# A change to a kernel

A Trainium2 kernel in Tile. Each change is traced through the code before it is run; then its result is given, and at the end why.

## The inputs

From the reference program:

~~~python
D_MODEL = 1024
BATCH = 1
SEQ = 512
DEPTH = 1
GLA_HEADS = 4
GLA_DK = 64
GLA_DV = 128
GLA_LOWRANK = 16
GLA_TAU = 16.0
GLA_CHUNK = 64
MOBA_HEADS = 8
MOBA_DH = 64
MOBA_BLOCK = 256
MOBA_TOPK = 3
MOBA_QCHUNK = 128
REL_BUCKETS = 32
REL_MAX_DIST = 128
MEM_LEN = 256
MEM_HEADS = 4
MEM_DH = 128
N_GROUPS = 4
EXPERTS_PER_GROUP = 8
N_EXPERTS = N_GROUPS * EXPERTS_PER_GROUP
TOPK_IN_GROUP = 2
D_EXPERT = 512
MOE_BLOCK = 128
EPS = 1e-6
GLA_QK = GLA_HEADS * GLA_DK
GLA_V = GLA_HEADS * GLA_DV
MOBA_W = MOBA_HEADS * MOBA_DH
MEM_W = MEM_HEADS * MEM_DH
IN_SPLITS = (GLA_QK, GLA_QK, GLA_V, GLA_V, GLA_LOWRANK, MOBA_W, MOBA_W, MOBA_W, D_MODEL, D_MODEL)
D_IN = sum(IN_SPLITS)
SPLIT_POINTS = tuple(sum(IN_SPLITS[:i + 1]) for i in range(len(IN_SPLITS) - 1))
kernel_name = 'hybrid_gla_moba_hmoe_block'
_drawn_inputs = setup_inputs
def setup_inputs(seed: int = 0) -> dict:
    key = jax.random.key(seed)
    ks = jax.random.split(key, 26)
    f32 = jnp.float32
    L = DEPTH
    def nrm(k, shape, scale):
        return jax.random.normal(k, shape, f32) * scale
    def gain(k, shape):
        return 1.0 + 0.02 * jax.random.normal(k, shape, f32)
    return {
        'x': nrm(ks[0], (BATCH, SEQ, D_MODEL), 1.0),
        'mem': nrm(ks[1], (BATCH, MEM_LEN, D_MODEL), 1.0),
        'g_mem': gain(ks[2], (D_MODEL,)),
        'rel_bias': nrm(ks[3], (REL_BUCKETS, MOBA_HEADS), 0.5),
        'g_mix': gain(ks[4], (L, D_MODEL)),
        'w_in': nrm(ks[5], (L, D_MODEL, D_IN), D_MODEL ** -0.5),
        'w_alpha_up': nrm(ks[6], (L, GLA_LOWRANK, GLA_QK), GLA_LOWRANK ** -0.5),
        'b_alpha': nrm(ks[7], (L, GLA_QK), 0.1),
        'g_gla_head': gain(ks[8], (L, GLA_HEADS, GLA_DV)),
        'w_proj_gla': nrm(ks[9], (L, GLA_V, D_MODEL), GLA_V ** -0.5),
        'w_proj_moba': nrm(ks[10], (L, MOBA_W, D_MODEL), MOBA_W ** -0.5),
        'w_out': nrm(ks[11], (L, D_MODEL, D_MODEL), D_MODEL ** -0.5),
        'g_cross': gain(ks[12], (L, D_MODEL)),
        'w_cq': nrm(ks[13], (L, D_MODEL, MEM_W), D_MODEL ** -0.5),
        'w_ckv': nrm(ks[14], (L, D_MODEL, 2 * MEM_W), D_MODEL ** -0.5),
        'w_co': nrm(ks[15], (L, MEM_W, D_MODEL), MEM_W ** -0.5),
        'g_moe': gain(ks[16], (L, D_MODEL)),
        'w_router_group': nrm(ks[17], (L, D_MODEL, N_GROUPS), D_MODEL ** -0.5),
        'b_router_group': nrm(ks[18], (L, N_GROUPS), 0.01),
        'w_router_expert': nrm(ks[19], (L, D_MODEL, N_EXPERTS), D_MODEL ** -0.5),
        'b_router_expert': nrm(ks[20], (L, N_EXPERTS), 0.01),
        'w_exp_gate': nrm(ks[21], (L, N_EXPERTS, D_MODEL, D_EXPERT), D_MODEL ** -0.5),
        'w_exp_up': nrm(ks[22], (L, N_EXPERTS, D_MODEL, D_EXPERT), D_MODEL ** -0.5),
        'w_exp_down': nrm(ks[23], (L, N_EXPERTS, D_EXPERT, D_MODEL), D_EXPERT ** -0.5),
        'g_final': gain(ks[24], (D_MODEL,)),
    }
def setup_inputs(seed=0):
    import zlib
    import numpy as np
    out = dict(_drawn_inputs(seed))
    spreads = {}
    factors = {'g_mem': 6.391,
     'g_gla_head': 3.826,
     'g_cross': 8.0,
     'b_router_group': 22.688,
     'b_router_expert': 26.8,
     'g_final': 8.145,
     'g_moe': 8.0}
    for name, (base, spread) in spreads.items():
        noise = np.random.default_rng([zlib.crc32(name.encode()), seed]).standard_normal(out[name].shape)
        drawn = base * np.exp(spread * noise) if base else spread * noise
        out[name] = __import__('jax').numpy.asarray(drawn.astype(out[name].dtype))
    for name, factor in factors.items():
        out[name] = (out[name] * factor).astype(out[name].dtype)
    return out
~~~

## The kernel

This version passes the check below. Parts that the changes do not touch are left out, as marked.

~~~python
import math
from contextlib import ExitStack
from itertools import islice
import numpy as np
import concourse.bass as bass
import concourse.tile as tile
from concourse import mybir
from concourse._compat import with_exitstack
F32 = mybir.dt.float32
F32R = mybir.dt.float32r
BF16 = mybir.dt.bfloat16
I32 = mybir.dt.int32
U8 = mybir.dt.uint8
U32 = mybir.dt.uint32
AF = mybir.ActivationFunctionType
ALU = mybir.AluOpType
AX = mybir.AxisListType
P = 128
T = 512
NT = T // P
D = 1024
KD = D // P
NE = 32
CAP = 64
ESTR = 512
NX = (2 * T) // CAP
MASKED = -1.0e30
LOWEST = -3.0e38
EPS = 1e-6
def _t5_buckets():
    n = np.arange(256)
    nf = np.maximum(n, 1).astype(np.float32)
    large = 16 + (np.log(nf / np.float32(16)) / np.float32(math.log(8.0)) * np.float32(16)).astype(np.int32)
    large = np.minimum(large, 31)
    return np.where(n < 16, n, large)
def _shape_constants():
    p = np.arange(P)
    tri = ((p[:, None] <= p[None, :]) & (p[:, None] // 64 == p[None, :] // 64)).astype(np.float32)
    upper = (p[:, None] < p[None, :]).astype(np.float32)
    jcode = np.array([ESTR * e + s for e in range(4) for s in range(CAP)], np.float32)
    e512 = np.arange(NE, dtype=np.float32) * ESTR
    row = np.concatenate([jcode, e512, np.arange(NE, dtype=np.float32), np.arange(NX, dtype=np.float32)])
    keep = np.concatenate(
        [np.eye(P, dtype=np.float32), np.tile(row, (P, 1)), (p % CAP).astype(np.float32)[:, None]], axis=1
    )
    onehot = np.zeros((P, 256), np.float32)
    bucket = _t5_buckets()
    for u in range(256):
        onehot[bucket[255 - u], u] += 1.0
        onehot[31, u] -= 1.0
    early = np.concatenate([tri, upper, onehot], axis=1)
    return np.ascontiguousarray(keep), np.ascontiguousarray(early)
C_KEEP, C_EARLY = _shape_constants()
def bcast_rows(ap, n):
    return bass.AP(tensor=ap.tensor, offset=ap.offset, ap=[[0, P], [1, n]])
@with_exitstack
def block_kernel(ctx, tc, x, mem, g_mem, rel_bias, g_mix, w_in, w_alpha_up, b_alpha, g_gla_head, w_proj_gla,
# ... lines 58 to 61 left out
    V, S, G, PE, SY = nc.vector, nc.scalar, nc.gpsimd, nc.tensor, nc.sync
# ... lines 63 to 66 left out
    cp = ctx.enter_context(tc.tile_pool(name="cp", bufs=1))
    bp = ctx.enter_context(tc.tile_pool(name="bp", bufs=NB))
    mp = ctx.enter_context(tc.tile_pool(name="mp", bufs=MB))
    sp = ctx.enter_context(tc.tile_pool(name="sp", bufs=4))
    pp = ctx.enter_context(tc.tile_pool(name="pp", bufs=8, space=bass.MemoryType.PSUM))
    dp = ctx.enter_context(tc.tile_pool(name="dp", bufs=1, space=bass.MemoryType.DRAM))
    ctx.enter_context(tc.manual_schedule(engines=MANUAL))
    def blk(name, shape, dt=F32):
        return bp.tile([P] + list(shape), dt, tag="b", name=name)
    packed = []
    def med(name, shape, dt=F32, parts=P):
        if packed and name in ("oha", "hid"):
            return packed[0](shape)
        return mp.tile([parts] + list(shape), dt, tag="m", name=name)
    def small(name, shape, dt=F32, bufs=4):
        return sp.tile([P] + list(shape), dt, tag=f"s_{name}", name=name, bufs=bufs)
    def ps(name, shape, parts=P):
        return pp.tile([parts] + list(shape), F32, tag="p", name=name)
    def cut(b):
        at = [0]
        def take(shape, dt=F32):
            size = math.prod(shape) * mybir.dt.size(dt) // 4
            o, at[0] = at[0], at[0] + size
            ap = b[:, o:at[0]]
            if dt != F32:
                ap = ap.bitcast(dt)
            return ap.rearrange("p (a b) -> p a b", b=shape[-1]) if len(shape) > 1 else ap
        return take
    def rows2(name, n, w=T, dt=F32):
        per = 1024 // w
        b = [blk(f"{name}{i}", [per, w], dt) for i in range(-(-n // per))]
        return [b[k // per][:, k % per, :] for k in range(n)]
    def hilo(name, n=KD, w=T):
        return rows2(name + "h", n, w, F32R), rows2(name + "l", n, w, F32R)
    def f(ap):
        return ap.bitcast(F32)
    def mm3(o, lh, ll, rh, rl, first, last):
        PE.matmul(o, lh, rh, start=first, stop=False)
        PE.matmul(o, lh, rl, start=False, stop=False)
        PE.matmul(o, ll, rh, start=False, stop=last)
    def mm(o, l, r, first=True, last=True, **kw):
        PE.matmul(o, l, r, start=first, stop=last, **kw)
    def tcol(t):
        return slice(t * P, (t + 1) * P)
    marks = set()
    def weave(main, fill):
        for req in main:
            if isinstance(req, str):
                while req not in marks:
                    next(fill)
            else:
                while req > 0:
                    step = next(fill, None)
                    if step is None:
                        break
                    req -= step
    def drain(*gens):
        for g in gens:
            for _ in g:
                pass
    def chain(*gens):
        for g in gens:
            yield from g
    plan, loaded, ready, used = [], [], [], [0]
    def wview(w):
        return w.rearrange("(k p) n -> p k n", p=P)
    def add_feat(w, c0, nt):
        for i in range(nt):
            plan.append((wview(w)[:, :, c0 + i * P:c0 + (i + 1) * P], KD, P))
    def add_rows(w, c0, n, kparts=(4, 4)):
        kk = 0
        for kn in kparts:
            plan.append((wview(w)[:, kk:kk + kn, c0:c0 + n], kn, n))
            kk += kn
# ... lines 141 to 164 left out
    def split(hi, lo, src, eng=V):
        S.activation(hi, src, AF.Copy)
        eng.tensor_tensor(lo, src, f(hi), op=ALU.subtract)
    def wload(n):
        while len(loaded) < min(n, len(plan)):
            src, k, w = plan[len(loaded)]
            raw = blk("wraw", [k, w])
            SY.dma_start(raw, src)
            loaded.append(raw)
    def wsplit(n, eng=V):
        wload(n)
        while len(ready) < min(n, len(plan)):
            _, k, w = plan[len(ready)]
            hi, lo = blk("whi", [k, w], F32R), blk("wlo", [k, w], F32R)
            split(hi, lo, loaded[len(ready)], eng)
            ready.append((hi, lo))
    def wnext(k, n):
        i = used[0]
        assert plan[i][1:] == (k, n), (i, plan[i][1:], k, n)
        used[0] += 1
        wload(i + 1 + AHEAD)
        wsplit(i + 1 + SAHEAD)
        return ready[i]
    keep = cp.tile([P, C_KEEP.shape[1]], F32, name="keep")
    x_in = [blk(f"xi{t}", [D]) for t in range(NT)]
    g_row = bp.tile([1, D], F32, tag="b", name="g_row")
    SY.dma_start(g_row, g_mix)
    for c in range(2):
        SY.dma_start(x_in[0][:, 512 * c:512 * c + 512], x[0:P, 512 * c:512 * c + 512])
    SY.dma_start(keep[:, 0:P], c_keep[:, 0:P])
    wload(1)
    SY.dma_start(x_in[1], x[P:2 * P, :])
    wload(5)
    for t in range(2, NT):
        SY.dma_start(x_in[t], x[t * P:(t + 1) * P, :])
    SY.dma_start(keep[:, P:], c_keep[:, P:])
    ident = keep[:, 0:128]
    jc = keep[:, 128:384]
    e512 = keep[:, 384:416]
    e32 = keep[:, 416:448]
    ix = keep[:, 448:448 + NX]
    pslot = keep[:, 448 + NX:449 + NX]
    first, route = cut(blk("first", [D])), cut(blk("route", [D]))
    early = first([512])
    SY.dma_start(early, c_early)
    tri = early[:, 0:128]
    wup = first([256])[0:17, :]
    SY.dma_start(wup[0:16, :], w_alpha_up)
    SY.dma_start(wup[16:17, :], b_alpha.rearrange("(a d) -> a d", a=1))
    relb = first([8])[0:32, :]
    SY.dma_start(relb, rel_bias)
    neghalf = cp.tile([P, 4], F32, name="neghalf")
    ones_b = cp.tile([P, P], BF16, name="ones_b")
    V.memset(ones_b, 1.0)
    V.memset(neghalf, -0.5)
    ones_r = med("ones_r", [P])
    V.memset(ones_r, 1.0)
    upper = route([P], BF16)
    e4 = route([NE], BF16)
    gmask = first([4, P], U8)
    def keep_warm(n):
        o = ps("warm", [P])
        for _ in range(n):
            mm(o, ones_b, ones_b)
    S.activation(small("warm", [1]), neghalf[:, 0:1], AF.Silu)
    keep_warm(WARM[0])
# ... lines 231 to 236 left out
    def rms_scale(rows, eng=S):
        junk = blk("junk", [D])
        ss = small("ss", [1])
        ms = small("ms", [1])
        if eng is V:
            V.tensor_tensor_reduce(out=junk, in0=rows, in1=rows, scale=1.0 / D, scalar=EPS, op0=ALU.mult, op1=ALU.add,
                                   accum_out=ms)
        else:
            S.activation(junk, rows, AF.Square, accum_out=ss)
            V.tensor_scalar(ms, ss, 1.0 / D, EPS, op0=ALU.mult, op1=ALU.add)
        r = small("rr", [1])
        G.tensor_tensor(r, ms, neghalf[:, 0:1], op=ALU.pow)
        return r
    def norm_rows(rows, gain):
        return scaled_rows(rows, rms_scale(rows), gain)
    def scaled_rows(rows, r, gain):
        xr = blk("xr", [D])
        V.scalar_tensor_tensor(xr, rows, r, gain, op0=ALU.mult, op1=ALU.mult)
        return xr
    class Feat:
        def __init__(self, name, n=KD, w=T):
            self.per = 1024 // w
            self.hb = [blk(f"{name}h{i}", [self.per, w], F32R) for i in range(n // self.per)]
            self.lb = [blk(f"{name}l{i}", [self.per, w], F32R) for i in range(n // self.per)]
            self.hi = [self.hb[k // self.per][:, k % self.per, :] for k in range(n)]
            self.lo = [self.lb[k // self.per][:, k % self.per, :] for k in range(n)]
        def put(self, k0, cols, src):
            parts = [((k0 + j) // self.per, src[:, j:j + self.per, :]) for j in range(0, src.shape[1], self.per)]
            for b, part in parts:
                S.activation(self.hb[b][:, :, cols], part, AF.Copy)
            for b, part in parts:
                V.tensor_tensor(self.lb[b][:, :, cols], part, f(self.hb[b][:, :, cols]), op=ALU.subtract)
    def to_feat(xr, dst, t, between=lambda: None):
        for h in range(2):
            if h:
                between()
            t_ps = ps("tps", [4, P])
            for j in range(4):
                PE.transpose(t_ps[:, j, :], xr[:, (4 * h + j) * P:(4 * h + j + 1) * P], ident)
            dst.put(4 * h, tcol(t), t_ps)
    def feat(o, wh, wl, xh, xl, us=0.65):
        nk = len(xh)
        for k in range(nk):
            mm3(o, wh[:, k, :], wl[:, k, :], xh[k], xl[k], k == 0, k == nk - 1)
            yield us
    def in_feat(n, evac, src, mark=None, w=T):
        for i in range(n):
            wh, wl = wnext(KD, P)
            o = ps("fo", [w])
            yield from feat(o, wh, wl, src.hi, src.lo, 0.65 * w / T)
            evac(i, o)
        marks.add(mark)
# ... lines 289 to 305 left out
    junk = blk("junk", [2, 512])
    S.activation(junk[:, 0], x_in[0][:, 0:512], AF.Square, scale=1.0 / math.sqrt(D), accum_out=ssq[:, 0:1])
    V.tensor_tensor_reduce(out=junk[:, 1], in0=x_in[0][:, 512:], in1=x_in[0][:, 512:], scale=1.0 / D, scalar=EPS,
                           op0=ALU.mult, op1=ALU.add, accum_out=ssq[:, 1:2])
# ... lines 310 to 359 left out
    tbd = dp.tile([8, P, 384], F32, name="tbd")
    tbias = []
    def load_bias():
        SY.dma_start(tbd, tb.rearrange("h (a u) -> h a u", a=1).to_broadcast([8, P, 384]))
        tbias.extend(rows2("tbias", 8, 256))
        tap = tbd[:, :, :]
        for h in range(8):
            SY.dma_start(tbias[h], bass.AP(tensor=tap.tensor, offset=tap.offset + 127 + P * 384 * h,
                                           ap=[[383, P], [1, 256]]))
# ... lines 369 to 387 left out
    def queries(i, o):
        rows = rows2(f"qm{i}", 2, dt=F32R)
        for a, own in enumerate(halves):
            S.activation(rows[a][own], o[own], AF.Copy, scale=0.125)
        for a, own in enumerate(halves):
            V.scalar_tensor_tensor(rows[a][halves[1 - a]], o[own], 0.125, f(rows[a][own]), op0=ALU.mult,
                                   op1=ALU.subtract)
            qmT.append(rows[a])
    def project():
        yield from in_feat(2, lambda i, o: S.activation(qk[2 + i], o, AF.Copy), hT)
        yield from in_feat(2, lambda i, o: S.activation(qk[i], o, AF.Copy, scale=0.125), hT, mark="qk")
        for j in range(2):
            yield from in_rows(256, lambda t, o: S.activation(vg[t][:, 256 * j:256 * j + 256], o, AF.Copy), hT)
        marks.add("v")
        yield from in_feat(4, keys, hT)
        yield from in_feat(4, queries, hT)
        vm.extend(rows2("vm", NT))
        for j in range(2):
            yield from in_rows(256, lambda t, o: S.activation(vm[t][:, 256 * j:256 * j + 256], o, AF.Copy), hT)
    gla_out = []
    def gla():
        at_ps = ps("at_ps", [T], parts=16)
        for t in range(NT):
            PE.transpose(at_ps[:, tcol(t)], alr[:, t, :], ident)
        alrT = med("alrT", [T], parts=17)
        G.memset(alrT, 1.0)
        V.tensor_copy(alrT[0:16, :], at_ps)
        ghb = med("ghb", [512])
        SY.dma_start(ghb, bcast_rows(g_gla_head, 512))
        yield 2.0
        loga = blk("loga", [NT, 256])
        zz, ab = [], []
        for i in range(2):
# ... lines 421 to 423 left out
            zz.append(z_ps.rearrange("p a b -> p (a b)"))
            ab.append(med("tmp", [512]))
            S.activation(ab[i], zz[i], AF.Abs)
        for i in range(2):
# ... lines 428 to 435 left out
        yield "qk"
        q3, k4s, decs, st = [None] * 2, [None] * 2, [None] * 2, [None] * 2
        def c3(ap):
            return ap.rearrange("p (c t) -> p c t", t=64)
        for hp in range(2):
# ... lines 441 to 443 left out
            b_sb, dm, q1, k2 = rows2(f"gw{hp}", 4)
            q3[hp] = med("q3", [512])
            k4s[hp] = k4 = med("k4", [512])
            S.activation(b_sb, b_ps, AF.Copy, scale=1.0 / 16.0)
            bv = c3(b_sb)
            V.tensor_tensor(c3(dm), bv, bv[:, :, 31:32].to_broadcast([P, 8, 64]), op=ALU.subtract)
            S.activation(q1, dm, AF.Exp)
            S.activation(k2, dm, AF.Exp, scale=-1.0)
            V.tensor_tensor(q1, qk[hp], q1, op=ALU.mult)
            V.tensor_tensor(k2, qk[2 + hp], k2, op=ALU.mult)
            V.tensor_tensor(c3(dm), bv[:, :, 63:64].to_broadcast([P, 8, 64]), bv, op=ALU.subtract)
            S.activation(k4, dm, AF.Exp)
            V.tensor_tensor(k4, qk[2 + hp], k4, op=ALU.mult)
            decs[hp] = dec = small("dec", [8], bufs=2)
            S.activation(dec, bv[:, :, 63], AF.Exp)
            S.activation(q3[hp], b_sb, AF.Exp)
            V.tensor_tensor(q3[hp], qk[hp], q3[hp], op=ALU.mult)
            yield 6.0
            for half in range(2):
                sl = slice(64 * half, 64 * half + 64)
                a_ps = ps("a_ps", [NT, P])
                for t in range(NT):
                    mm(a_ps[:, t, :], k2[sl, tcol(t)], q1[sl, tcol(t)])
# ... lines 467 to 469 left out
            for t in range(NT):
                PE.transpose(kr_ps[:, t, :], k4[:, tcol(t)], ident)
            kr = med("kr", [NT, P])
            V.tensor_copy(kr, kr_ps)
            yield GF[hp]
# ... lines 475 to 483 left out
            for c in range(7):
                kv = kv_ps[c % 2][:, c // 2, :]
                if c == 0:
                    V.tensor_copy(st[hp][:, 1, :], kv)
                else:
                    V.scalar_tensor_tensor(st[hp][:, c + 1, :], st[hp][:, c, :], dec[:, c:c + 1], kv, op0=ALU.mult,
                                           op1=ALU.add)
            yield 2.0
        for t in range(NT):
            G.tensor_tensor(rg[t], rg[t], ghb, op=ALU.mult)
        def finish(t, ot):
            t_ps = ps("ogt", [4, P])
            for h in range(4):
                PE.transpose(t_ps[:, h, :], ot[:, h, :], ident)
            og.put(0, tcol(t), t_ps)
# ... lines 499 to 501 left out
        for t in range(NT):
            o_ps = [ps(f"o_ps{half}", [2, P]) for half in range(2)]
            sq = med("tmp", [4, P])
            for half in range(2):
                sl = slice(64 * half, 64 * half + 64)
# ... lines 507 to 520 left out
            G.tensor_tensor(rr, ss, neghalf, op=ALU.pow)
            ot = med("ot", [4, P])
            for h in range(4):
                V.scalar_tensor_tensor(ot[:, h, :], o_ps[h % 2][:, h // 2, :], rr[:, h:h + 1], rg[t][:, tcol(h)],
# ... lines 525 to 538 left out
    def gates():
        for z in (zg, zm):
            z.extend(rows2("z", 8))
            yield from in_feat(8, lambda i, o: S.activation(z[i], o, AF.Copy), hT)
    def moba():
        def scores(hp, i):
            L = (i + 1) * P
# ... lines 546 to 569 left out
        def normalise(i, res):
            for pr, sm in res:
                if i > 1:
                    V.tensor_tensor(sm[:, 0:1], sm[:, 0:1], sm[:, 1:2], op=ALU.add)
                ri = small("ri", [1])
                V.reciprocal(ri, sm[:, 0:1])
                V.tensor_scalar(pr[:, 0:(i + 1) * P], pr[:, 0:(i + 1) * P], ri, None, op0=ALU.mult)
        def transposed(i, res):
            pts = []
            for pr, _ in res:
                t_ps = ps("ptp", [i + 1, P])
                for j in range(i + 1):
                    PE.transpose(t_ps[:, j, :], pr[:, tcol(j)], ident)
                pt = med("pt", [i + 1, P])
                S.activation(pt, t_ps, AF.Copy)
                pts.append(pt)
            return pts
        def values(hp, i, pts, o_ps):
            for j in range(i + 1):
                for half in range(2):
                    h = 2 * hp + half
                    sl = slice(64 * half, 64 * half + 64)
                    mm(o_ps[sl, tcol(i)], vm[j][:, h * 64:(h + 1) * 64], pts[half][:, j, :], j == 0, j == i,
                       skip_group_check=True)
        items = [(hp, i) for hp in range(4) for i in range(NT)]
        prev, o_ps = None, {}
        def finish(hp, i, pts):
            if i == 0:
                o_ps[hp] = ps("mo_ps", [T])
            values(hp, i, pts, o_ps[hp])
            if i == NT - 1:
                split(om.hi[hp], om.lo[hp], o_ps[hp])
        for hp, i in items:
# ... lines 603 to 650 left out
        def part(o, t, ks):
            for k in ks:
                mm3(o, mT.hi[k][:, tcol(t)], mT.lo[k][:, tcol(t)], wos[k // 2][0][:, k % 2, :],
                    wos[k // 2][1][:, k % 2, :], k == 0, k == KD - 1)
# ... lines 655 to 696 left out
    gcol = cp.tile([P, KD], F32, name="gcol")
    V.tensor_copy(gcol, gps)
    V.tensor_tensor(wr, wr, gcol.rearrange("p (k a) -> p k a", a=1).to_broadcast([P, KD, 40]), op=ALU.mult)
    SC = 1.0 / math.sqrt(128.0)
# ... lines 701 to 705 left out
    def c_scores(t):
        sc_c[t] = [ps("cs_ps", [2, 256]) for hh in range(2)]
        for h in range(4):
            mm(sc_c[t][h // 2][:, h % 2, :], qc[h][:, tcol(t)], kc[:, h, :])
    def c_exp(t):
        pr_c[t] = []
        for s_ps in sc_c.pop(t):
            nm = small("nm2", [2])
            V.tensor_reduce(nm, s_ps, axis=AX.X, op=ALU.max)
            V.tensor_scalar(nm, nm, -SC, None, op0=ALU.mult)
            pr = med("prc", [2, 256])
            sm = small("sm2", [2])
            for a in range(2):
                S.activation(pr[:, a, :], s_ps[:, a, :], AF.Exp, bias=nm[:, a:a + 1], scale=SC,
                             accum_out=sm[:, a:a + 1])
            pr_c[t].append((pr, sm))
    def c_normalise(t):
        for pr, sm in pr_c[t]:
            ri = small("ri2", [2])
            V.reciprocal(ri, sm)
            for a in range(2):
                V.tensor_scalar(pr[:, a, :], pr[:, a, :], ri[:, a:a + 1], None, op0=ALU.mult)
    def c_transpose(t):
        pt_c[t] = ptc = blk("ptc", [4, 2, P])
        for hh, (pr, _) in enumerate(pr_c.pop(t)):
            t_ps = ps("ptc_ps", [4, P])
            for a in range(2):
                for j in range(2):
                    PE.transpose(t_ps[:, 2 * a + j, :], pr[:, a, tcol(j)], ident)
            S.activation(ptc[:, 2 * hh:2 * hh + 2].rearrange("p a j q -> p (a j) q"), t_ps, AF.Copy)
    def c_values(t):
        ptc = pt_c.pop(t)
        o_ps = ps("co_ps", [4, P])
        for h in range(4):
            for j in range(2):
                mm(o_ps[:, h, :], vc[:, j, tcol(h)], ptc[:, h, j, :], j == 0, j == 1)
        oc[t] = med("och", [4, P], F32R), med("ocl", [4, P], F32R)
        split(*oc[t], o_ps)
    def c_out(t, c):
# ... lines 745 to 756 left out
    def c_residual(t, c):
        xs = x_sb[t][:, 512 * c:512 * c + 512]
        V.tensor_tensor(xs, x2o.pop((t, c)), xs, op=ALU.add)
        junk = med("sqj", [512])
        S.activation(junk, xs, AF.Square, scale=1.0 / math.sqrt(D), accum_out=ssq[t][:, c:c + 1])
    def c_feat(t, h):
        t_ps = ps("hx_ps", [4, P])
        for j in range(4):
            PE.transpose(t_ps[:, j, :], x_sb[t][:, (4 * h + j) * P:(4 * h + j + 1) * P], ident)
        S.activation(hx[t][:, 4 * h:4 * h + 4, :], t_ps, AF.Copy)
    def c_logits(t):
        l_ps = ps("l_ps", [40])
        for k in range(KD):
            mm(l_ps, hx[t][:, k, :], wr[:, k, :], k == 0, k == KD - 1)
        V.scalar_tensor_tensor(lg[:, t, :], l_ps, r2[t], rbias, op0=ALU.mult, op1=ALU.add)
    def c_scale(t):
        ms = small("ms", [1])
        V.scalar_tensor_tensor(ms, ssq[t][:, 0:1], EPS, ssq[t][:, 1:2], op0=ALU.add, op1=ALU.add)
        r2[t] = small("rr", [1])
        G.tensor_tensor(r2[t], ms, neghalf[:, 0:1], op=ALU.pow)
    def c_high(t):
        S.activation(xrh[t], x_sb[t], AF.Copy, scale=r2[t])
    def c_low(t, cs=(0, 1)):
        for c in cs:
            h = slice(512 * c, 512 * c + 512)
            V.scalar_tensor_tensor(xrl[t][:, h], x_sb[t][:, h], r2[t], f(xrh[t][:, h]), op0=ALU.mult, op1=ALU.subtract)
    def load_gate_up(e):
        for q in range(4):
            for w in (w_exp_gate, w_exp_up):
                b = blk("we", [2, 512])
                SY.dma_start(b, wexp(w, e, 2 * q, 2 * q + 2))
                yield b
    def load_down(e):
        for q in range(4):
            b = blk("we", [D])
            SY.dma_start(b.rearrange("p (k n) -> p k n", k=1), wexp(w_exp_down, e, q, q + 1))
            yield b
# ... lines 794 to 796 left out
    def eload(n):
        while eloads[0] < min(n, 12 * NE):
            e = eloads[0] // 12
            blocks[e].append(next(experts[e]))
            eloads[0] += 1
    def wexp(w, e, k0, k1):
        if isinstance(e, int):
            return w[0][e].rearrange("(k p) n -> p k n", p=P)[:, k0:k1, :]
        return w[0][e].rearrange("a (k p) n -> p (a k) n", p=P)[:, k0:k1, :]
    def rt(name, shape, dt=F32):
        return cp.tile([P] + list(shape), dt, name="rt_" + name)
    def bc(ap, shape):
        return ap.to_broadcast([P] + shape)
    gl = lg[:, :, 0:4]
    top = [route([NT, 8]) for i in range(3)]
    gm, m1, m2 = (m[:, :, 0:1] for m in top)
    OH = [route([NT, NE]) for i in range(2)]
    OHb = rt("OHb", [NT, NE], BF16)
    code = rt("code", [NT, 2])
    def first_max(i, vals, t):
        V.max(top[i][:, t, :], vals)
        at = small("at", [8], U32, bufs=2)
        V.max_index(at, top[i][:, t, :], vals)
        pos = small("pos", [1], bufs=2)
        V.tensor_copy(pos, at[:, 0:1])
        return pos
    def c_route(t):
        g = first_max(0, lg[:, t, 0:8], t)
        pen = small("pen", [4, 1], bufs=2)
        V.tensor_scalar(pen[:, :, 0], e32[:, 0:4], g, MASKED, op0=ALU.not_equal, op1=ALU.mult)
        el = small("el", [NE], bufs=1)
        V.tensor_tensor(el.rearrange("p (g j) -> p g j", g=4), lg[:, t, 8:40].rearrange("p (g j) -> p g j", g=4),
                        bc(pen, [4, 8]), op=ALU.add)
        V.tensor_scalar(OH[0][:, t, :], e32, first_max(1, el, t), None, op0=ALU.is_equal)
        el2 = small("el2", [NE], bufs=1)
        V.scalar_tensor_tensor(el2, OH[0][:, t, :], MASKED, el, op0=ALU.mult, op1=ALU.add)
        V.tensor_scalar(OH[1][:, t, :], e32, first_max(2, el2, t), None, op0=ALU.is_equal)
        V.tensor_tensor(OHb[:, t, :], OH[0][:, t, :], OH[1][:, t, :], op=ALU.add)
    def c_code(t):
        rk_ps = ps("rk_ps", [NE])
        mm(rk_ps, ones_b, e4, True, False)
        for s in range(t):
            mm(rk_ps, ones_b, OHb[:, s, :], False, False)
        mm(rk_ps, upper, OHb[:, t, :], False, True)
        for i in range(2):
            junk = small("rkj", [NE], bufs=1)
            V.tensor_tensor_reduce(out=junk, in0=rk_ps, in1=OH[i][:, t, :], scale=1.0, scalar=0.0, op0=ALU.mult,
                                   op1=ALU.add, accum_out=code[:, t, i:i + 1])
    def tile_hots(oh, rel, t, ns, a=None):
        a = med("oha", [ns]) if a is None else a
        V.tensor_scalar(a, jc[:, 0:ns], rel[:, t, 0:1], None, op0=ALU.is_equal)
        V.scalar_tensor_tensor(oh[:, t, :], jc[:, 0:ns], rel[:, t, 1:2], a, op0=ALU.is_equal, op1=ALU.add)
    def c_gather_part(t, kk, q):
        for a in range(2):
            mm(g0[kk][:, a, :], (xrh, xrl)[q][t][:, tcol(2 * kk + a)], oh[:, t, :], t == 0 and a == 0 and q == 0,
               t == NT - 1 and q == 1, skip_group_check=True)
    def c_gather(t, kks=range(KD // 2)):
        for kk in kks:
            if t == 0:
                g0[kk] = ps("g_ps", [2, 4 * CAP])
            for q in range(2):
                if not (t == NT - 1 and q == 0):
                    c_gather_part(t, kk, q)
            if t == NT - 1:
                k = 2 * kk
                S.activation(xT[k], g0[kk][:, 0, :], AF.Copy, scale=gcol[:, k:k + 1])
                V.tensor_scalar(xT[k + 1], g0[kk][:, 1, :], gcol[:, k + 1:k + 2], None, op0=ALU.mult)
    ge, gs, ex, den = (route([NT, n]) for n in (4, 1, 1, 1))
    wts = rt("wts", [NT, 2])
    sid = rt("sid", [NE])
    cw = []
    def c_weights():
        V.tensor_tensor(ge, gl, bc(gm, [NT, 4]), op=ALU.subtract)
        V.tensor_tensor(ex, m2, m1, op=ALU.subtract)
        S.activation(ge, ge, AF.Exp)
        S.activation(ex, ex, AF.Exp)
        V.tensor_reduce(gs, ge, axis=AX.X, op=ALU.add)
        V.scalar_tensor_tensor(den, ex, 1.0, gs, op0=ALU.add, op1=ALU.mult)
        V.reciprocal(wts[:, :, 0:1], den)
        V.tensor_tensor(wts[:, :, 1:2], wts[:, :, 0:1], ex, op=ALU.mult)
        V.tensor_scalar(sid, e512, pslot, None, op0=ALU.add)
    def c_bcast():
        cw.extend(blk(f"cw{q}", [2, T]) for q in range(2))
        for q, src in enumerate((code, wts)):
            for i in range(2):
                b_ps = ps("cb_ps", [T])
                for t in range(NT):
                    PE.transpose(b_ps[:, tcol(t)], bc(src[:, t, i:i + 1], [P]), ident)
                S.activation(cw[q][:, i, :], b_ps, AF.Copy)
                yield
    g0, oh = {}, blk("oh", [NT, 4 * CAP], F32R)
    xT = rows2("xT", KD, 4 * CAP)
    vgen = chain(*(in_rows(256, lambda t, o, j=j: S.activation(vc[:, t, 256 * j:256 * j + 256], o, AF.Copy), mn, nt=2)
                   for j in range(2)))
# ... lines 891 to 898 left out
    drain(vgen)
    wco.extend(wnext(2, 512) for _ in range(2))
    eload(PRE[0])
    c_transpose(0)
    c_scores(2)
    c_transpose(1)
    c_values(0)
    wco.extend(wnext(2, 512) for _ in range(2))
    c_scores(3)
    c_exp(2)
    for t in range(NT):
        c_out(t, 0)
        if t:
            c_route(t - 1)
        else:
            c_normalise(2)
        c_residual(t, 0)
        c_out(t, 1)
        c_residual(t, 1)
        if t + 1 < NT:
            c_values(t + 1)
        else:
            eload(PRE[2])
            c_gather(0, [2, 3])
# ... lines 923 to 925 left out
        if t:
            c_code(t - 1)
            tile_hots(oh, code, t - 1, 4 * CAP)
        if t == NT - 1:
            c_gather(1, LATE[0])
# ... lines 931 to 948 left out
    c_code(NT - 1)
    tile_hots(oh, code, NT - 1, 4 * CAP)
    c_low(NT - 1)
    for kk in range(KD // 2):
# ... lines 953 to 957 left out
    def spill_list():
        ct_ps = ps("ct_ps", [NE])
        for t in range(NT):
            mm(ct_ps, ones_b, OHb[:, t, :], t == 0, t == NT - 1)
        extra = rt("extra", [NE])
        V.tensor_scalar(extra, ct_ps, float(CAP), None, op0=ALU.is_gt)
        for j in range(2, T // CAP):
            V.scalar_tensor_tensor(extra, ct_ps, float(CAP * j), extra, op0=ALU.is_gt, op1=ALU.add)
        yield
        cum = [rt(f"cum{i}", [NE]) for i in range(2)]
# ... lines 968 to 973 left out
        yield
        le = med("le", [NX, NE])
        cum_b = bc(cum.rearrange("p (a n) -> p a n", a=1), [NX, NE])
        V.tensor_tensor(le, cum_b, bc(ix.rearrange("p (x a) -> p x a", a=1), [NX, NE]), op=ALU.is_le)
        xe = rt("xe", [NX])
        V.tensor_reduce(xe, le, axis=AX.X, op=ALU.add)
        yield
        V.tensor_tensor(le, cum_b, le, op=ALU.mult)
        xb = rt("xb", [NX])
        V.tensor_reduce(xb, le, axis=AX.X, op=ALU.max)
        yield
        V.tensor_tensor(xb, ix, xb, op=ALU.subtract)
        V.tensor_scalar(xb, xb, 1.0, float(CAP), op0=ALU.add, op1=ALU.mult)
        V.scalar_tensor_tensor(xb, xe, float(ESTR), xb, op0=ALU.mult, op1=ALU.add)
        xi = rt("xi", [1 + NX], I32)
        V.tensor_copy(xi[:, 0:1], cum[:, NE - 1:NE])
        V.tensor_scalar(xi[:, 1:1 + NX], xe, float(NE - 1), None, op0=ALU.min)
        spilled.extend((xi, xb))
    def group_hots(g):
        rel = small("rel", [NT, 2], bufs=2)
        V.tensor_scalar(rel, code, -float(4 * ESTR * g), None, op0=ALU.add)
        oh = blk("oh", [NT, 4 * CAP], F32R)
        for t in range(NT):
            tile_hots(oh, rel, t, 4 * CAP)
        return oh
    def gather(oh, xT, ns):
        for k in range(KD):
            o = ps("g_ps", [ns])
            for t in range(NT):
                for q, src in enumerate((xrh, xrl)):
                    mm(o, src[t][:, tcol(k)], oh[:, t, :], t == 0 and q == 0, t == NT - 1 and q == 1)
            S.activation(xT[k], o, AF.Copy, scale=gcol[:, k:k + 1])
            yield
    def slot_rows(codes):
        ot = med("ot", [T], F32R)
        oa = med("oa", [T])
        V.tensor_scalar(oa, cw[0][:, 0, :], codes, None, op0=ALU.is_equal)
        V.scalar_tensor_tensor(ot, cw[0][:, 1, :], codes, oa, op0=ALU.is_equal, op1=ALU.add)
        ws = small("ws", [2])
        for i in range(2):
            V.scalar_tensor_tensor(oa, cw[0][:, i, :], codes, cw[1][:, i, :], op0=ALU.is_equal, op1=ALU.mult,
                                   accum_out=ws[:, i:i + 1])
        V.tensor_tensor(ws[:, 0:1], ws[:, 0:1], ws[:, 1:2], op=ALU.add)
        return ot, ws
    def gate_up(g_ps, k, xk, w):
        for c in range(2):
            for q in range(2):
                mm(g_ps[64 * c:64 * c + 64, q, :], xk, w[2 * (k // 2) + q][:, k % 2, 256 * c:256 * c + 256],
                   k == 0 and q == 0, k == KD - 1, skip_group_check=True)
    def hidden(g_ps, ws):
        hid = med("hid", [4, P])
        row = hid[:, 0:2, :].rearrange("p a b -> p (a b)")
        S.activation(row, g_ps[:, 0, :], AF.Silu)
        V.scalar_tensor_tensor(row, row, ws[:, 0:1], g_ps[:, 1, :], op0=ALU.mult, op1=ALU.mult)
        return hid
    def hidden_t(hid):
        t_ps = ps("ht_ps", [2, P])
        for a in range(2):
            PE.transpose(t_ps[:, a, :], hid[:, a, :], ident)
        S.activation(hid[:, 2:4, :], t_ps, AF.Copy)
        return hid[:, 2:4, :]
    def down(hid_t, w):
        y_ps = [ps("y_ps", [512]) for c in range(2)]
        for ft in range(4):
            for c in range(2):
                mm(y_ps[c][64 * c:64 * c + 64], hid_t[:, ft % 2, 64 * (ft // 2):64 * (ft // 2) + 64],
                   w[8 + ft][:, 512 * c:512 * c + 512], ft == 0, ft == 3, skip_group_check=True)
        ys = [med("ys", [512], F32R) for c in range(2)]
        for c in range(2):
            ho, lo = slice(64 * c, 64 * c + 64), slice(64 - 64 * c, 128 - 64 * c)
            S.activation(ys[c][ho], y_ps[c][ho], AF.Copy)
            V.tensor_tensor(ys[c][lo], y_ps[c][ho], f(ys[c][ho]), op=ALU.subtract)
        return ys
    def combine(ot, ys):
        for t in range(NT):
            for c in range(2):
                o = ps("c_ps", [512])
                mm(o, ot[:, tcol(t)], ys[c])
                xs = x_sb[t][:, 512 * c:512 * c + 512]
                V.tensor_tensor(xs, o, xs, op=ALU.add)
                yield t, c
    def overflow(xi, xb):
        n_extra = nc.values_load(xi[0:1, 0:1], min_val=0, max_val=NX - 1,
                                 skip_runtime_bounds_check_because="2 T assignments fill fewer than NX whole blocks")
        with tc.For_i(0, n_extra, 1, iteration_sync='staggered') as i:
            e = nc.sync.value_load(xi[0:1, bass.ds(i + 1, 1)], min_val=0, max_val=NE - 1)
            packed.append(cut(blk("loop", [D])))
            w = list(load_gate_up(bass.ds(e, 1)))
            base = small("base", [1], bufs=1)
            V.tensor_copy(base, xb[:, bass.ds(i, 1)])
            rel = small("relx", [NT, 2], bufs=1)
            V.tensor_scalar(rel, code, base, None, op0=ALU.subtract)
            codes = small("codes", [1], bufs=1)
            V.tensor_tensor(codes, pslot, base, op=ALU.add)
            oh, part, xT = blk("oh", [NT, CAP], F32R), med("oha", [CAP]), rows2("xT", KD, CAP)
            for t in range(NT):
                tile_hots(oh, rel, t, CAP, part)
            drain(gather(oh, xT, CAP))
            ot, ws = slot_rows(codes)
            g_ps = ps("gu_ps", [2, 256])
            for k in range(KD):
                gate_up(g_ps, k, xT[k], w)
# ... lines 1076 to 1078 left out
    def steps(g, n):
        for _ in range(n):
            next(g, None)
    acc = {}
    def x_half(t, c):
        return x_sb[t][:, 512 * c:512 * c + 512]
    def preload(parts):
        for t, c in parts:
            acc[t, c] = ps("c_ps", [512])
            mm(acc[t, c], ident, x_half(t, c), True, False)
    bcast, slot, spill = c_bcast(), None, spill_list()
    comb, gat = iter(()), iter(())
    xT_next, oh_next = None, None
    for e in range(NE):
        w = blocks[e]
        if e == SPILL_AT:
            drain(comb)
            eload(12 * e + PRE[4])
            overflow(*spilled)
        eload(12 * e + 12 + PRE[3 if e < 4 else 5][e % 4])
        if e % 4 == 0 and e:
            xT = xT_next
        g_ps = ps("gu_ps", [2, 256])
        s0 = (e % 4) * CAP
        for k in range(KD):
            gate_up(g_ps, k, xT[k][:, s0:s0 + CAP], w)
            if e == 0 and k >= BC_AT:
                next(bcast, None)
                if k == BC_AT + 3:
                    slot = slot_rows(sid[:, 0:1])
            if e == NE - 1:
                steps(comb, LAST_COMB[k])
            elif k >= KD - COMB[e % 4][0]:
                next(comb, None)
        if e % 4 == GAT_AT and e + 4 - GAT_AT < NE:
            xT_next = rows2("xT", KD, 4 * CAP)
            gat = gather(oh_next, xT_next, 4 * CAP)
        hid = hidden(g_ps, slot[1])
        last = iter(PRELOAD if e == NE - 1 else ())
        if e == NE - 1:
            drain(comb)
        steps(comb, COMB[e % 4][1])
        preload(islice(last, LAST_PRE[0]))
        steps(gat, GATS[e % 4][0])
        hid_t = hidden_t(hid)
        drain(comb)
        preload(islice(last, LAST_PRE[1]))
        steps(gat, GATS[e % 4][1])
        ot = slot[0]
# ... lines 1128 to 1139 left out
    def last_product(t, c):
        o = acc.get((t, c)) or ps("c_ps", [512])
        mm(o, ot[:, tcol(t)], ys[c], (t, c) not in acc)
        x3[t, c] = o
    def last_sum(t, c):
        if (t, c) not in acc:
            xs = x_half(t, c)
            V.tensor_tensor(xs, x3[t, c], xs, op=ALU.add)
            x3[t, c] = xs
    def square(t, c):
        S.activation(blk("sqj", [512]), x3[t, c], AF.Square, scale=1.0 / math.sqrt(D), accum_out=ssq[t][:, c:c + 1])
    def scale(t):
        ms = small("ms", [1])
        V.scalar_tensor_tensor(ms, ssq[t][:, 0:1], EPS, ssq[t][:, 1:2], op0=ALU.add, op1=ALU.add)
        r = small("rr", [1])
        G.tensor_tensor(r, ms, neghalf[:, 0:1], op=ALU.pow)
        return r
    def finish(t, c, r):
        gain = gf[:, 512 * c:512 * c + 512]
        o = xg.get((t, c))
        if o:
            S.activation(o, o, AF.Copy, scale=r)
        else:
            o = blk("xo", [512])
            V.scalar_tensor_tensor(o, x3[t, c], r, gain, op0=ALU.mult, op1=ALU.mult)
        SY.dma_start(out[tcol(t), 512 * c:512 * c + 512], o)
# ... lines 1166 to 1188 left out
    r[2] = scale(2)
    finish(1, 0, r[1])
    r[3] = scale(3)
    finish(1, 1, r[1])
    for t in (2, 3):
        for c in range(2):
            finish(t, c, r[t])
OH_AT, GAT_AT, GATS = 1, 2, ((0, 0), (0, 0), (2, 2), (2, 2))
COMB = ((3, 3), (3, 3), (5, 2), (5, 2))
LAST_COMB, LAST_PRE = (0, 0, 1, 2, 2, 2, 1, 0), (1, 1)
PRELOAD = (0, 0), (0, 1), (1, 0), (1, 1)
ON_POOL = ()
MEM_AT, WOS = (0, 1), {5: 4, 6: 4}
LATE = [], [], range(4)
BC_AT = 2
GF = (2.0, 8.0)
KDUP = "SV"
NB = 48
WARM = (14, 12)
SPILL_AT = 28
AHEAD, SAHEAD = 4, 2
FILL = (4, 3), (5, 3), (5, 4), (5, 4)
MANUAL = None
PRE = (8, 16, 16, (21, 19, 17, 15), 12, (15, 15, 15, 13))
MB = 5
_INS = ['x', 'mem', 'g_mem', 'rel_bias', 'g_mix', 'w_in', 'w_alpha_up', 'b_alpha', 'g_gla_head', 'w_proj_gla',
        'w_proj_moba', 'w_out', 'g_cross', 'w_cq', 'w_ckv', 'w_co', 'g_moe', 'w_router_group', 'b_router_group',
        'w_router_expert', 'b_router_expert', 'w_exp_gate', 'w_exp_up', 'w_exp_down', 'g_final']
_OUTS = [((1, 512, 1024), 'float32')]
def kernel(**inputs):
    import concourse.bacc as _bacc
    import concourse.tile as _tile
    from concourse.bass_utils import run_bass_kernel_spmd as _run
    nc = _bacc.Bacc("TRN2", target_bir_lowering=False, num_devices=1)
    arrays, args = {}, []
    named = [(name, np.ascontiguousarray(inputs[name])) for name in _INS]
    for name, a in named + [("c_keep", C_KEEP), ("c_early", C_EARLY)]:
        arrays[f"in_{name}_dram"] = a
        args.append(nc.dram_tensor(f"in_{name}_dram", a.shape, mybir.dt.from_np(a.dtype), kind="ExternalInput").ap())
    for i, (shape, dtype) in enumerate(_OUTS):
        dt = mybir.dt.from_np(np.dtype(dtype))
        args.append(nc.dram_tensor(f"out_{i}_dram", shape, dt, kind="ExternalOutput").ap())
    with _tile.TileContext(nc) as tc:
# ... lines 1232 to 1235 left out
~~~

## The check

Each version is built for the chip and then run in the instruction-level simulator with its race detector on. The run must end, and the outputs must be finite and agree with the reference within bounds. A version can fail by a data race, a semaphore race, a deadlock, NaN or inf, wrong values, a read of memory that it has not written, or a refusal by the build. The simulator fills memory that was never written with NaN and refuses most reads of bytes that still belong to an earlier tile. Tile gives a tile its slot at its first write; tiles of one tag take their slots in the order in which the code first writes them, while other ready work may be reordered; a deadlock over slots is found when the kernel is built.

## Change 1, to the kernel above

~~~diff
--- before.py
+++ after.py
@@ -9,6 +9,7 @@
 F32 = mybir.dt.float32
 F32R = mybir.dt.float32r
 BF16 = mybir.dt.bfloat16
+I16 = mybir.dt.int16
 I32 = mybir.dt.int32
 U8 = mybir.dt.uint8
 U32 = mybir.dt.uint32
@@ -876,7 +877,7 @@
         V.tensor_tensor(wts[:, :, 1:2], wts[:, :, 0:1], ex, op=ALU.mult)
         V.tensor_scalar(sid, e512, pslot, None, op0=ALU.add)
     def c_bcast():
-        cw.extend(blk(f"cw{q}", [2, T]) for q in range(2))
+        cw.extend((med("codes", [2, T], I16), blk("wts", [2, T])))
         for q, src in enumerate((code, wts)):
             for i in range(2):
                 b_ps = ps("cb_ps", [T])
@@ -1006,7 +1007,7 @@
             yield
     def slot_rows(codes):
         ot = med("ot", [T], F32R)
-        oa = med("oa", [T])
+        oa = ps("oa", [T])
         V.tensor_scalar(oa, cw[0][:, 0, :], codes, None, op0=ALU.is_equal)
         V.scalar_tensor_tensor(ot, cw[0][:, 1, :], codes, oa, op0=ALU.is_equal, op1=ALU.add)
         ws = small("ws", [2])
@@ -1195,7 +1196,7 @@
             finish(t, c, r[t])
 OH_AT, GAT_AT, GATS = 1, 2, ((0, 0), (0, 0), (2, 2), (2, 2))
 COMB = ((3, 3), (3, 3), (5, 2), (5, 2))
-LAST_COMB, LAST_PRE = (0, 0, 1, 2, 2, 2, 1, 0), (1, 1)
+LAST_COMB, LAST_PRE = (0, 0, 2, 2, 2, 2, 0, 0), (1, 1)
 PRELOAD = (0, 0), (0, 1), (1, 0), (1, 1)
 ON_POOL = ()
 MEM_AT, WOS = (0, 1), {5: 4, 6: 4}
~~~

### Trace

1. The hunks, in order.
- `I16` is a new dtype name.
- `c_bcast`: `cw[0]` moves from a `blk` tile (tag "b", F32) to `med("codes", [2, T], I16)` (pool mp, tag "m", `MB = 5`). `cw[1]` stays a `blk`, renamed "wts".
- `slot_rows`: `oa` moves from tag "m" to `ps("oa", [T])`, tag "p", 8 banks.
- `LAST_COMB` becomes (0,0,2,2,2,2,0,0).

2. Does int16 hold the codes? A code is 512·e plus a rank: at most 512·31 + 511 = 16383, below 32767, and integral. The writer is `S.activation(cw[q][:, i, :], b_ps, AF.Copy)` for q = 0, i = 0 and 1, so both rows are written before `slot_rows` at k = BC_AT + 3 = 5 (`next(bcast)` runs at k = 2, 3, 4, 5: four rows). The Trainium skill's Vector page says computation is fp32 with integers converted, exact below 2^24. The compares keep their meaning.

3. Is `oa` legal in PSUM? It is 512 fp32 = 2 KiB, one bank, written with a 4-byte dtype. `V.scalar_tensor_tensor(ot, cw[0][:, 1, :], codes, oa, ...)` has one PSUM tensor input. The third operation writes `oa` with in0 and in1 in SBUF. The Trainium skill's PSUM page permits both. Only V touches `oa`, after V wrote it.

4. Bytes of tag "m": int16 [2, 512] is 2048 bytes per partition, equal to [512] fp32. The slot size does not grow.

5. `LAST_COMB`: old sum 0+0+1+2+2+2+1+0 = 8; new sum 0+0+2+2+2+2+0+0 = 8. `combine` yields 4·2 = 8 times, so the last expert still takes all of it during `gate_up`. The old sum also indicates that no combine step is taken elsewhere between `comb`'s creation and the next trip.

6. Does a long-lived tile in tag "m" leave enough slots? `cw[0]` is read by each `slot_rows` up to the last expert's, so "codes" holds one of 5 slots from e = 0 on. Four remain for `ot`, `hid`, two `ys` and the others.

7. Lifetimes at trip e = 1. Trip 0 made ot(0) at k = 5 and ys(0)[0], ys(0)[1] in `down`. Lines 1128 to 1139 are left out. However, `hidden(g_ps, slot[1])` needs expert 1's weights, and the only printed assignment of a slot is for e = 0, so ot(1) and its `ws` come from a `slot_rows` in trip 0's omitted tail. ot(1) is needed by expert 1's combine, later than its `hid`.

8. Trip e = 1 by hand, COMB[1] = (3, 3):
- k = 5, 6, 7: combine steps 1 to 3, (0,0), (0,1), (1,0).
- `hid = hidden(g_ps, slot[1])`: first write of hid(1), a tag "m" tile.
- `steps(comb, 3)`: steps 4 to 6, ending at (2,1).
- `hid_t = hidden_t(hid)`: `t_ps = ps("ht_ps", ...)`, first written by a transpose of hid(1).
- `drain(comb)`: steps 7 and 8, `mm(o, ot[:, tcol(3)], ys[c])` for c = 0 and 1.

Live when hid(1) asks for a slot: codes, ot(0), ys(0)[0], ys(0)[1], ot(1). That is 5 of 5. The passing kernel had the last four plus hid, exactly 5. `oa` was already dead there, so moving it frees nothing at this point.

9. Could reordering save it, by running steps 7 and 8 before hid(1) is written? Each writes a new `o = ps("c_ps", [512])` in tag "p". Tiles of one tag are first written in code order, and ht_ps precedes these two c_ps tiles. ht_ps is first written by `PE.transpose(t_ps[:, a, :], hid[:, a, :], ident)`, which reads hid(1). The cycle is: hid(1) waits for a slot held by ot(0) or a ys(0); ys(0)[0] is last read by step 7 and ot(0) and ys(0)[1] by step 8; steps 7 and 8 wait behind ht_ps; ht_ps waits for hid(1). No free bank breaks this, because the obstacle is tag order.

10. Other trips: for e % 4 of 2 or 3, COMB is (5, 2), so 7 steps precede `hidden_t` and ys[0] can be released; live with hid is codes, ot(e−1), ys[1], ot(e), hid = 5, which fits. Trips 0 and 1 modulo 4 do not. `med` diverts "hid" only when `packed` is non-empty, and it is filled in `overflow` at e = 28, too late for e = 1.

11. Forecast: dtype, PSUM operands and step counts hold. The remaining fault is the sixth live tile in a five-slot tag at e = 1, closed into a cycle by tag "p" order. It does not depend on data, and the build should report a slot deadlock. The reservation is the omitted tail of the expert loop.

Verdict before the run: it deadlocks (chance of passing: 7 in 100).

### Result

The version deadlocked.

~~~text
DeadlockException: Deadlock detected!
Tile hid_5113 (needed by I-5114, InstActivation from kernel.py::1027) is waiting for a slot of tag 'm' of pool 'mp' (bufs=5); all of that tag's slots are held by codes_4966, ot_5004, ot_5027, ys_5045, ys_5046.
If the tiles on a line above must be live at the same time, raise bufs= for their tag or give some of them another tag.
  line 1232, in kernel: with _tile.TileContext(nc) as tc:
~~~

## Trying a fix

Steps 6 to 9 found it: codes_4966 is the long-lived tile, and hid_5113 the sixth claimant for bufs=5. The codes need a slot outside tag 'm'; tag "b" held them before, no printed line claims that slot, and MB = 6 would cost SBUF.

~~~diff
--- before.py
+++ after.py
@@ -878,5 +878,5 @@
         V.tensor_scalar(sid, e512, pslot, None, op0=ALU.add)
     def c_bcast():
-        cw.extend((med("codes", [2, T], I16), blk("wts", [2, T])))
+        cw.extend((blk("codes", [2, T], I16), blk("wts", [2, T])))
         for q, src in enumerate((code, wts)):
             for i in range(2):
~~~

Tag "m" then holds two ot, two ys and hid, five of five, as in the passing kernel. Tag "b" gets codes and wts in the old order, and the int16 tile fits its 4 KiB slot. The int16 codes, the new LAST_COMB and oa in PSUM stay. The remaining risk is a fault that the deadlock hid, chiefly oa's place in the order of tag "p" around the left-out tail; its readers are short Vector operations, so a pass is likely. Chance of passing: 88 in 100.

The patched version passed the check.

The pass confirms that moving `codes` out of tag "m" cures the deadlock, and the rest of the change passes beside it, though no run tested a hunk alone and the patched version was not run on a chip. It gives up the tag "b" slot that the change had freed: 2 KiB of codes hold a 4 KiB slot. `COMB` of (5, 2) throughout would likely free a `ys` before `hidden_t`, untested and dependent on left-out lines.

## Why change 1 failed

A rule that suffices for this deadlock is the stated one that tiles of one tag are first written in code order; a slot comes back only after its tile's last use. The passing kernel kept the codes in tag "b", which left four holders plus `hid`, exactly `MB = 5`. Moving `oa` to PSUM releases nothing at this point, because `oa` was already dead.

On a chip. The build stops while the instructions are being ordered, so no program exists and nothing reaches a chip.

The trace in hindsight. The forecast was right, and by the real cause. Steps 8 and 9 decided it: the five holders counted there agree with the message in kind and number.

Step 10 is false in "Trips 0 and 1 modulo 4 do not": e = 0 has no earlier expert, so only `codes`, `ot` and `hid` are live, 3 of 5. At e = 28 `drain(comb)` runs before `overflow`, so expert 27's `ot` and `ys` are released before `hid` is written, and that trip fits as well. The step also gives e = 31 the (5, 2) of `COMB`; that trip follows `LAST_COMB`, whose eight steps all precede `hidden`, so only `ot` and `hid` are live there, 2 of 5. Its "which fits" for the remaining trips is not settled by the printed lines: it leaves out `le` of `spill_list`, a tag "m" tile that lives across a `yield` and whose place in the loop is not printed.

Step 7 rested on the left-out tail of the expert loop for expert 1's `ot`; `ot_5027`, numbered before the two `ys`, supports it. The failing build stopped before the int16 codes, the PSUM `oa` and the new `LAST_COMB` could run; the patched version keeps all three and passes, as steps 2, 3 and 5 expected of them.

To carry over. When a tile that lives through a loop is moved into a small rotating tag, recount the live tiles at each first write in every kind of trip. Then check whether the steps that would free a slot wait on the tile that needs it, by its data, by an engine order fixed with `tc.manual_schedule`, or by a tag's first-write order, as here through tag "p".
